# A change to a kernel

A Trainium2 kernel in Tile. Each change is traced through the code before it is run; then its result is given, and at the end why.

## The inputs

From the reference program:

~~~python
D_MODEL = 1024
BATCH = 1
SEQ = 256
DEPTH = 2
HEAD_DIM = 64
N_DIFF_HEADS = 4
DIFF_V_DIM = 2 * HEAD_DIM
DIFF_QK = N_DIFF_HEADS * 2 * HEAD_DIM
DIFF_WIDTH = N_DIFF_HEADS * DIFF_V_DIM
N_FOX_HEADS = 8
FOX_WIDTH = N_FOX_HEADS * HEAD_DIM
N_BUCKETS = 32
MAX_DISTANCE = 128
Q_BLOCK = 128
N_KEYS = 128
N_EXPERTS = N_KEYS * N_KEYS
PEER_HEADS = 8
PEER_TOPK = 16
PEER_QDIM = 256
PEER_HALF = PEER_QDIM // 2
TOKEN_BLOCK = 128
EPS = 1e-6
IN_SIZES = (DIFF_QK, DIFF_QK, DIFF_WIDTH, FOX_WIDTH, FOX_WIDTH, FOX_WIDTH, N_FOX_HEADS, D_MODEL, D_MODEL)
IN_WIDTH = sum(IN_SIZES)
CTX_LEN = 256
GRID_W = 64
N_MOD = 9
D_FF = 2816
FNET_GROUPS = 4
FNET_GROUP_DIM = 128
FNET_DIM = FNET_GROUPS * FNET_GROUP_DIM
NA_HEADS = 8
NA_HEAD_DIM = 64
NA_DIM = NA_HEADS * NA_HEAD_DIM
NA_KH = 8
NA_KW = 16
AB_IN_DIM = FNET_DIM + 3 * NA_DIM
AB_OUT_DIM = FNET_DIM + NA_DIM
MLA_HEADS = 8
MLA_NOPE = 128
MLA_ROPE = 64
MLA_V = 128
MLA_Q_RANK = 384
MLA_KV_RANK = 128
ROPE_BASE = 10000.0
def setup_inputs(seed=0):
    out = dict(first_inputs(seed))
    for name, value in second_inputs(seed + 1).items():
        if name != "x":
            out[name + "_2"] = value
    return out
def setup_inputs(seed=0):
    import zlib
    import numpy as np
    out = dict(_drawn_inputs(seed))
    spreads = {}
    factors = {'b_forget': 2.676,
     'diff_subln_g': 4.432,
     'norm2_g': 6.366,
     'final_norm_g': 2.815,
     'norm_g_2': 8.0,
     'ab_rpb_2': 8.0,
     'mla_g_q_2': 8.0,
     'mla_g_kv_2': 26.296,
     'final_g_2': 7.883}
    for name, (base, spread) in spreads.items():
        noise = np.random.default_rng([zlib.crc32(name.encode()), seed]).standard_normal(out[name].shape)
        drawn = base * np.exp(spread * noise) if base else spread * noise
        out[name] = __import__('jax').numpy.asarray(drawn.astype(out[name].dtype))
    for name, factor in factors.items():
        out[name] = (out[name] * factor).astype(out[name].dtype)
    return out
~~~

## The kernel

This version passes the check below. Parts that the changes do not touch are left out, as marked.

~~~python
import math
from contextlib import ExitStack
import concourse.bass as bass
import concourse.tile as tile
from concourse import mybir
F32 = mybir.dt.float32
F32R = mybir.dt.float32r
U32 = mybir.dt.uint32
AF = mybir.ActivationFunctionType
ALU = mybir.AluOpType
AX = mybir.AxisListType
NEG = -1.0e30
EPS = 1e-6
DEPTH = 2
DFF_CH = 22
ADA = dict(gate=5, norm2=0, na=9, ffn=3, mixe=3)
AHEAD, NAT, NAT0 = 17, 15, 10
SMB, SBB, PSM = 4, 4, (2, 1, 1)
MIXSPLIT = lambda nc, i: None
class Emit:
    def __init__(self, tc, ctx, a):
        self.tc, self.nc, self.ctx, self.a = tc, tc.nc, ctx, a
        nc = self.nc
        self.const = ctx.enter_context(tc.tile_pool(name="const", bufs=1))
        self.ring = ctx.enter_context(tc.tile_pool(name="ring", bufs=1))
        self.ps = ctx.enter_context(tc.tile_pool(name="psum", bufs=4, space=bass.MemoryType.PSUM))
        self.small = ctx.enter_context(tc.tile_pool(name="small", bufs=4))
    def sec(self, n):
        pass
    def phase_psum(self, es, name, **bufs):
        self.pp = es.enter_context(self.tc.tile_pool(name="ps_" + name, bufs=1, space=bass.MemoryType.PSUM,
                                                     reuse_waits="tile"))
        self.pbufs = bufs
    def psum(self, shape, tag):
        return self.pp.tile(shape, F32, tag=tag, name=tag, bufs=self.pbufs[tag])
    def psg(self, shape):
        return self.ps.tile(shape, F32, tag="A", name="A")
    def load(self, src, n):
        raw = self.ring.tile([128, 2048], F32, tag="raw", name="raw", bufs=3)
        self.nc.sync.dma_start(raw[:, :n], src)
        return raw
    def split(self, raw, n, eng=None):
        nc = self.nc
        hi = self.ring.tile([128, 2048], F32R, tag="hi", name="hi", bufs=2)
        lo = self.ring.tile([128, 2048], F32R, tag="lo", name="lo", bufs=2)
        for o in range(0, n, 1024):
            c = slice(o, min(n, o + 1024))
            nc.scalar.activation(hi[:, c], raw[:, c], AF.Copy)
            e = eng[o // 1024] if isinstance(eng, tuple) else eng or nc.vector
            e.tensor_tensor(lo[:, c], raw[:, c], hi[:, c].bitcast(F32), op=ALU.subtract)
        return hi, lo
    def weights(self, src, n, eng=None):
        return self.split(self.load(src, n), n, eng)
    def mm3(self, out, l, r, first, last):
        nc = self.nc
        nc.tensor.matmul(out, l[0], r[0], start=first, stop=False)
        nc.tensor.matmul(out, l[0], r[1], start=False, stop=False)
        nc.tensor.matmul(out, l[1], r[0], start=False, stop=last)
    def hilo(self, hi, lo, src):
        self.nc.scalar.activation(hi, src, AF.Copy)
        self.nc.vector.tensor_tensor(lo, src, hi.bitcast(F32), op=ALU.subtract)
    def rstd(self, ss, n, d):
        nc = self.nc
        m = self.small.tile([128, n], F32, tag="rm%d" % n, name="rm")
        nc.vector.tensor_scalar(m, ss, 1.0 / d, EPS, op0=ALU.mult, op1=ALU.add)
        r = self.small.tile([128, n], F32, tag="rr%d" % n, name="rr")
        nc.gpsimd.tensor_tensor(r, m, self.mhalf[:, :n], op=ALU.pow)
        return r
    def gbcast(self, pool, src, n, tag):
        t = pool.tile([128, n], F32, tag=tag, name=tag)
        self.nc.gpsimd.dma_start(t, src.partition_broadcast(128))
        return t
    def constants(self):
        nc, a, c = self.nc, self.a, self.const
        kp = c.tile([128, 364], F32, name="kpack")
# ... lines 76 to 83 left out
        self.iota = c.tile([128, 128], F32, name="iota")
        nc.gpsimd.iota(self.iota, pattern=[[1, 128]], base=0, channel_multiplier=0,
                       allow_small_or_imprecise_dtypes=True)
        self.ones = c.tile([128, 128], F32, name="ones")
        nc.vector.memset(self.ones, 1.0)
        self.mhalf = c.tile([128, 8], F32, name="mhalf")
        nc.vector.memset(self.mhalf, -0.5)
        self.mods = [c.tile([128, 72, 2], F32, name="mods%d" % l) for l in range(DEPTH)]
    def norm_tok(self, pool, X, g, hT, raw=None):
        nc = self.nc
        xg, dg = {}, []
        for tb in range(2):
            ss = []
            for b in range(2):
                c = slice(512 * b, 512 * b + 512)
                junk = pool.tile([128, 512], F32, tag="nsqj", name="nsqj", bufs=2)
                s_ = self.small.tile([128, 1], F32, tag="ss%d" % b, name="ss")
                nc.scalar.activation(junk, X[:, tb, c], AF.Square, accum_out=s_)
                ss.append(s_)
                xg[tb, b] = pool.tile([128, 512], F32, tag="njunk", name="xg", bufs=4)
                nc.vector.tensor_tensor(xg[tb, b], X[:, tb, c], g[:, c], op=ALU.mult)
            m0 = self.small.tile([128, 1], F32, tag="nm0", name="nm0")
            nc.vector.tensor_scalar(m0, ss[0], 1.0 / 1024, EPS, op0=ALU.mult, op1=ALU.add)
            m = self.small.tile([128, 1], F32, tag="nm1", name="nm1")
            nc.vector.tensor_scalar(m, ss[1], 1.0 / 1024, m0, op0=ALU.mult, op1=ALU.add)
            r = self.small.tile([128, 1], F32, tag="nr1", name="nr1")
            nc.gpsimd.tensor_tensor(r, m, self.mhalf[:, :1], op=ALU.pow)
            d = pool.tile([128, 128], F32, tag="ndiag", name="ndiag", bufs=2)
            nc.vector.tensor_scalar(d, self.ident, r, None, op0=ALU.mult)
            dg.append(d)
        for b in range(2):
            for tb in range(2):
                p = self.psg([128, 4, 128])
                for q in range(4):
                    nc.tensor.matmul(p[:, q, :], xg[tb, b][:, 128 * q:128 * q + 128], dg[tb], start=True, stop=True)
                sl = (slice(None), slice(4 * b, 4 * b + 4), slice(128 * tb, 128 * tb + 128))
                if hT is not None:
                    self.hilo(hT[0][sl], hT[1][sl], p)
                if raw is not None:
                    nc.vector.tensor_copy(raw[sl], p)
    def ada_setup(self):
        nc, a, c = self.nc, self.a, self.const
        self.ada_todo = [(l, nb) for l in range(DEPTH) for nb in range(18)]
        self.sc = c.tile([128, 8, 32], F32, name="adasc")
        nc.vector.memset(self.sc, 0.0)
        nc.scalar.activation(self.sc[:, :, 0:2], self.cv, AF.Silu)
    def ada(self, n):
        for _ in range(min(n, len(self.ada_todo))):
            self.ada_block(*self.ada_todo.pop(0))
    def ada_block(self, l, nb):
        nc, a = self.nc, self.a
        p = self.psg([128, 512])
        for kh in range(2):
            w = self.load(a["ada_w"][l, nb, kh], 2048)
            for cidx in range(4):
                nc.tensor.matmul(p[32 * cidx:32 * cidx + 32, :], self.sc[:, 4 * kh + cidx, :],
                                 w[:, 512 * cidx:512 * cidx + 512], start=kh == 0, stop=kh == 1,
                                 tile_position=(0, 32 * cidx))
        e = self.small.tile([128, 512], F32, tag="adae", name="adae", bufs=2)
        nc.scalar.activation(e, p, AF.Copy)
        p2 = self.psg([128, 4, 2])
        for q in range(4):
            nc.tensor.matmul(p2[:, q, :], e[:, 128 * q:128 * q + 128], self.adasel, start=True, stop=True)
        nc.vector.tensor_tensor(self.mods[l][:, 4 * nb:4 * nb + 4, :], p2,
                                self.adab[:, l, 4 * nb:4 * nb + 4].unsqueeze(2).to_broadcast([128, 4, 2]),
                                op=ALU.add)
    def softmax_rows(self, pool, ps, mask, nk, tag):
        nc = self.nc
        sb = pool.tile([128, 256], F32, tag=tag, name="sb", bufs=SBB)
        mx = pool.tile([128, 1], F32, tag="mx", name="mx", bufs=SMB)
        nc.vector.tensor_tensor_reduce(sb[:, :nk], ps, mask, 1.0, -3.0e38, ALU.add, ALU.max, mx)
        nm = pool.tile([128, 1], F32, tag="nm", name="nm", bufs=SMB)
        nc.vector.tensor_scalar(nm, mx, -1.0, None, op0=ALU.mult)
        s = pool.tile([128, 1], F32, tag="sm", name="sm", bufs=SMB)
        nc.scalar.activation(sb[:, :nk], sb[:, :nk], AF.Exp, bias=nm, accum_out=s)
        r = pool.tile([128, 1], F32, tag="sr", name="sr", bufs=SMB)
        nc.vector.reciprocal(r, s)
        return sb, r
    def mixer1(self, l, X):
        nc, a, tc = self.nc, self.a, self.tc
        lam_init = 0.8 - 0.6 * math.exp(-0.3 * l)
        with ExitStack() as es:
            P = es.enter_context(tc.tile_pool(name="mix%d" % l, bufs=1, reuse_waits="tile"))
            self.phase_psum(es, "mix%d" % l, S=PSM[0], T=PSM[1], Y=PSM[2])
            row = P.tile([128, 1424], F32, name="row")
            (nc.sync if l == 0 else nc.gpsimd).dma_start(row, a["mixrow"][l].partition_broadcast(128))
            g1, lam, subg, bfb = row[:, 0:1024], row[:, 1024:1280], row[:, 1280:1408], row[:, 1408:1424]
            pack = P.tile([128, 2560], F32, name="pack")
            nc.gpsimd.dma_start(pack, a["mixpack"][l])
            biasd = pack[:, 0:1536].rearrange("p (h k) -> p h k", h=4)
            maskf = pack[:, 1536:1920]
            tri = pack[:, 1920:2432].rearrange("p (b k) -> p b k", b=2)
            wffr = pack[:, 2432:2560].rearrange("p (k n) -> p k n", k=8)
            hT = (P.tile([128, 8, 256], F32R, name="hTh"), P.tile([128, 8, 256], F32R, name="hTl"))
            self.sec("m1norm")
            self.norm_tok(P, X, g1, hT)
            lp = P.tile([128, 2, 64], F32, name="lp")
            lv = lam.rearrange("p (a b d) -> p a b d", a=2, b=2)
            nc.vector.tensor_tensor(lp, lv[:, :, 0, :], lv[:, :, 1, :], op=ALU.mult)
            ls2 = P.tile([128, 2], F32, name="ls2")
            nc.vector.tensor_reduce(ls2, lp, axis=AX.X, op=ALU.add)
            nc.scalar.activation(ls2, ls2, AF.Exp)
            nlam = P.tile([128, 1], F32, name="nlam")
# ... lines 187 to 189 left out
            def fm_pair(i):
                w = self.weights(a["w_in_fm"][l, i], 2048, MIXSPLIT(nc, i))
                p = self.psg([128, 2, 256])
                for c in range(2):
                    for k in range(8):
                        o = (c * 8 + k) * 128
                        self.mm3(p[:, c, :], (w[0][:, o:o + 128], w[1][:, o:o + 128]),
                                 (hT[0][:, k, :], hT[1][:, k, :]), k == 0, k == 7)
                return p
            def tm_block(i):
                ps = [self.psg([128, 512]) for _ in range(2)]
                for kh in range(2):
                    w = self.weights(a["w_in_tm"][l, 2 * i + kh], 2048, MIXSPLIT(nc, 4 * i))
                    for tb in range(2):
                        for k4 in range(4):
                            k = 4 * kh + k4
                            ts = slice(128 * tb, 128 * tb + 128)
                            ws = slice(512 * k4, 512 * k4 + 512)
                            self.mm3(ps[tb], (hT[0][:, k, ts], hT[1][:, k, ts]), (w[0][:, ws], w[1][:, ws]),
                                     k == 0, k == 7)
                return ps
            qk = {}
            for nm in ("d", "f"):
                qT = P.tile([128, 4, 256], F32, name="qT" + nm)
                kP = P.tile([128, 4, 2, 256], F32, name="kP" + nm)
                nc.gpsimd.memset(kP[64:128, :, 0, :], 0.0)
                nc.gpsimd.memset(kP[0:64, :, 1, :], 0.0)
                qk[nm] = (qT, kP)
            vtok = {nm: P.tile([128, 2, 512], F32, name="v" + nm) for nm in ("d", "f")}
            self.sec("m1misc")
            def project(gi, nm):
# ... lines 221 to 225 left out
                for i in range(2):
                    p = fm_pair(4 * gi + 2 + i)
                    nc.vector.tensor_copy(kP[0:64, 2 * i:2 * i + 2, 0, :], p[0:64])
                    nc.vector.tensor_copy(kP[64:128, 2 * i:2 * i + 2, 1, :], p[64:128])
                ps = tm_block(gi)
                for tb in range(2):
                    nc.scalar.activation(vtok[nm][:, tb, :], ps[tb], AF.Copy)
            project(0, "d")
            wffh = P.tile([128, 8, 16], F32R, name="wffh")
            wffl = P.tile([128, 8, 16], F32R, name="wffl")
            self.hilo(wffh, wffl, wffr)
            pf = self.psum([128, 2, 16], "Y")
            for tb in range(2):
                for k in range(8):
                    ts = slice(128 * tb, 128 * tb + 128)
                    self.mm3(pf[:, tb, :], (hT[0][:, k, ts], hT[1][:, k, ts]),
                             (wffh[:, k, :], wffl[:, k, :]), k == 0, k == 7)
            sh = [128, 2, 16]
            z = P.tile(sh, F32, name="fz")
            nc.vector.tensor_tensor(z, pf, bfb.unsqueeze(1).to_broadcast(sh), op=ALU.add)
            az = P.tile(sh, F32, name="faz")
            nc.vector.scalar_tensor_tensor(az, z, -1.0, z, op0=ALU.mult, op1=ALU.max)
            ez = P.tile(sh, F32, name="fez")
            nc.scalar.activation(ez, az, AF.Exp, scale=-1.0)
            u1 = P.tile(sh, F32, name="fu1")
            nc.vector.tensor_scalar(u1, ez, 1.0, None, op0=ALU.add)
            d1 = P.tile(sh, F32, name="fd1")
            nc.vector.tensor_scalar(d1, u1, -1.0, None, op0=ALU.add)
            nc.vector.tensor_tensor(d1, ez, d1, op=ALU.subtract)
            ru = P.tile(sh, F32, name="fru")
            nc.vector.reciprocal(ru, u1)
            nc.vector.tensor_tensor(d1, d1, ru, op=ALU.mult)
            lu = P.tile(sh, F32, name="flu")
            nc.scalar.activation(lu, u1, AF.Ln)
            nc.vector.tensor_tensor(lu, lu, d1, op=ALU.add)
            lsg = P.tile([128, 2, 128], F32, name="flsg")
            nc.gpsimd.memset(lsg, 0.0)
            nc.vector.scalar_tensor_tensor(lsg[:, :, 0:16], z, 0.0, lu, op0=ALU.min, op1=ALU.subtract)
            pc = self.psum([128, 256], "Y")
            for tb in range(2):
                nc.tensor.matmul(pc, lsg[:, tb, :], tri[:, tb, :], start=tb == 0, stop=tb == 1)
            cT = P.tile([128, 256], F32, name="fcT")
            nc.scalar.activation(cT, pc, AF.Copy)
            yf = (P.tile([128, 4, 256], F32R, name="yfh"), P.tile([128, 4, 256], F32R, name="yfl"))
            yd = (P.tile([128, 4, 256], F32R, name="ydh"), P.tile([128, 4, 256], F32R, name="ydl"))
            self.sec("diff")
            qT, kP = qk["d"]
            for tb in range(2):
                nk = 128 * (tb + 1)
                ts = slice(128 * tb, 128 * tb + 128)
                po = self.psum([128, 4, 128], "Y")
                for h in range(4):
                    mk = biasd[:, h, 128 * tb:128 * tb + nk] if tb else biasd[:, h, 0:128]
                    p = self.psum([128, 2, 256], "S")
                    e = []
                    for m in range(2):
# ... lines 282 to 284 left out
                    nr = P.tile([128, 1], F32, tag="nr", name="nr", bufs=SMB)
# ... lines 286 to 288 left out
                    nc.vector.scalar_tensor_tensor(w[:, :nk], w[:, :nk], e[0][1], e[1][0][:, :nk],
                                                   op0=ALU.mult, op1=ALU.add)
                    pt = self.psum([128, 2, 128], "T")
                    for kb in range(tb + 1):
                        nc.tensor.transpose(pt[:, kb, :], w[:, 128 * kb:128 * kb + 128], self.ident)
                    wT = P.tile([128, 2, 128], F32, tag="wT", name="wT", bufs=4)
# ... lines 295 to 298 left out
                o = P.tile([128, 4, 128], F32, tag="njunk", name="do", bufs=4)
                nc.scalar.activation(o, po, AF.Copy)
                sq = P.tile([128, 4, 128], F32, tag="njunk", name="dsq", bufs=4)
                nc.vector.tensor_tensor(sq, o, o, op=ALU.mult)
                ss = self.small.tile([128, 4], F32, tag="ss4", name="ss4")
# ... lines 304 to 306 left out
                nc.vector.tensor_tensor(o, o, subg.unsqueeze(1).to_broadcast([128, 4, 128]), op=ALU.mult)
                pt = self.psum([128, 4, 128], "T")
                for h in range(4):
                    nc.tensor.transpose(pt[:, h, :], o[:, h, :], self.ident)
# ... lines 311 to 314 left out
            for tb in range(2):
                nk = 128 * (tb + 1)
                ts = slice(128 * tb, 128 * tb + 128)
                mk = maskf[:, 128 * tb:128 * tb + nk] if tb else maskf[:, 0:128]
                py = self.psum([128, 4, 128], "Y")
                for h in range(8):
                    p = self.psum([128, 256], "S")
                    dl = P.tile([128, 128], F32, tag="fdl", name="fdl", bufs=3)
                    nc.vector.tensor_scalar(dl, cT[:, ts], self.fsel[:, 0:1], self.fsel[:, 2 + h:3 + h],
                                            op0=ALU.mult, op1=ALU.add)
                    dr = P.tile([128, 256], F32, tag="fdr", name="fdr", bufs=3)
# ... lines 326 to 330 left out
                    nc.vector.tensor_scalar(sb[:, :nk], sb[:, :nk], r, None, op0=ALU.mult)
                    pt = self.psum([128, 2, 128], "T")
                    for kb in range(tb + 1):
                        nc.tensor.transpose(pt[:, kb, :], sb[:, 128 * kb:128 * kb + 128], self.ident)
                    wT = P.tile([128, 2, 128], F32, tag="wT", name="wT", bufs=4)
# ... lines 336 to 342 left out
            gab = P.tile([128, 16, 256], F32, name="gab")
            for i in range(8):
                p = fm_pair(8 + i)
                nc.vector.tensor_copy(gab[:, 2 * i:2 * i + 2, :], p)
                if i >= 8 - ADA["gate"]:
                    self.ada(1)
            for i in range(4):
                nc.scalar.activation(gab[:, 4 * i:4 * i + 4, :], gab[:, 4 * i:4 * i + 4, :], AF.Sigmoid)
            self.sec("do")
            mg = (P.tile([128, 8, 256], F32R, name="hTh"), P.tile([128, 8, 256], F32R, name="hTl"))
            td = P.tile([128, 8, 256], F32, name="kPd")
            for j, (nm, y) in enumerate((("w_do", yd), ("w_fo", yf))):
                for half in range(2):
                    w = self.weights(a[nm][l, half], 2048)
                    for q in range(0, 4, 2):
                        m = 4 * half + q
                        p = self.psg([128, 2, 256])
                        for z in range(2):
                            for k in range(4):
# ... lines 362 to 366 left out
                        else:
                            t = P.tile([128, 2, 256], F32, tag="mt", name="mt", bufs=2)
# ... lines 369 to 372 left out
            for dh in range(2):
                ps = [self.psg([128, 512]) for _ in range(2)]
                for kh in range(2):
                    w = self.weights(a["w_out"][l, 2 * dh + kh], 2048)
                    for tb in range(2):
                        ts = slice(128 * tb, 128 * tb + 128)
                        for k4 in range(4):
                            k = 4 * kh + k4
                            ws = slice(512 * k4, 512 * k4 + 512)
                            self.mm3(ps[tb], (mg[0][:, k, ts], mg[1][:, k, ts]), (w[0][:, ws], w[1][:, ws]),
                                     k == 0, k == 7)
                for tb in range(2):
                    xs = X[:, tb, 512 * dh:512 * dh + 512]
                    nc.vector.tensor_tensor(xs, ps[tb], xs, op=ALU.add)
    def peer(self, l, X, native_pairs, ahead):
        nc, a, tc = self.nc, self.a, self.tc
        with ExitStack() as es:
            P = es.enter_context(tc.tile_pool(name="peer%d" % l, bufs=1, reuse_waits="tile"))
            self.phase_psum(es, "peer%d" % l, S=1, T=1, U=2)
            hT = (P.tile([128, 8, 256], F32R, name="phTh"), P.tile([128, 8, 256], F32R, name="phTl"))
            idxT = P.tile([128, 3, 256], F32, name="idxT")
            def u_pair(pi):
                raw = self.load(a["expert_u"][l, pi], 2048)
                p = self.psum([128, 2, 256], "U")
                nat = pi < native_pairs
                if not nat:
                    w = self.split(raw, 2048)
                for c in range(2):
                    for k in range(8):
                        o = (c * 8 + k) * 128
                        if nat:
                            nc.tensor.matmul(p[:, c, :], raw[:, o:o + 128], hF[:, k, :], start=k == 0, stop=k == 7)
                        else:
                            self.mm3(p[:, c, :], (w[0][:, o:o + 128], w[1][:, o:o + 128]),
                                     (hT[0][:, k, :], hT[1][:, k, :]), k == 0, k == 7)
                act = P.tile([128, 2, 256], F32, tag="act", name="act", bufs=ahead)
                nc.scalar.activation(act, p, AF.Gelu)
                return act
            acts = {}
            hF = P.tile([128, 8, 256], F32, name="phF")
            with ExitStack() as es2:
                Q = es2.enter_context(tc.tile_pool(name="topk%d" % l, bufs=1, reuse_waits="tile"))
                g2 = self.gbcast(Q, a["norm2_g"][l], 1024, "g2")
                skT = Q.tile([128, 2, 128], F32, name="skT")
                nc.gpsimd.dma_start(skT, a["sub_keysT"][l])
                self.sec("norm2")
                self.norm_tok(Q, X, g2, hT)
                self.ada(ADA["norm2"])
                self.sec("query")
                S = [Q.tile([128, 16, 128], F32, name="S%d" % tb) for tb in range(2)]
                for i in range(8):
                    w = self.weights(a["w_query"][l, i], 2048, nc.gpsimd)
                    p = self.psg([128, 2, 256])
                    for c in range(2):
                        for k in range(8):
                            o = (c * 8 + k) * 128
                            self.mm3(p[:, c, :], (w[0][:, o:o + 128], w[1][:, o:o + 128]),
                                     (hT[0][:, k, :], hT[1][:, k, :]), k == 0, k == 7)
                    qT = Q.tile([128, 2, 256], F32, tag="qT", name="qT", bufs=2)
                    nc.scalar.activation(qT, p, AF.Copy)
                    p2 = self.psum([128, 2, 2, 128], "S")
                    for tb in range(2):
                        for c in range(2):
                            nc.tensor.matmul(p2[:, tb, c, :], qT[:, c, 128 * tb:128 * tb + 128], skT[:, c, :],
                                             start=True, stop=True)
                    for tb in range(2):
                        nc.scalar.activation(S[tb][:, 2 * i:2 * i + 2, :], p2[:, tb], AF.Copy)
                for b in range(2):
                    ks = slice(4 * b, 4 * b + 4)
                    nc.gpsimd.tensor_tensor(hF[:, ks, :], hT[0][:, ks, :].bitcast(F32), hT[1][:, ks, :].bitcast(F32),
                                            op=ALU.add)
                self.sec("nat0")
                for pi in range(NAT0):
                    acts[pi] = u_pair(pi)
                if l == DEPTH - 1:
                    while self.ada_todo and self.ada_todo[0][0] == 0:
                        self.ada(1)
                self.sec("topk")
                for tb in range(2):
                    V = Q.tile([128, 8, 2, 16], F32, tag="V", name="V", bufs=2)
                    I = Q.tile([128, 8, 2, 16], U32, tag="I", name="I", bufs=2)
                    for hp in range(16):
# ... lines 455 to 458 left out
                        s2 = Q.tile([128, 128], F32, tag="s2", name="s2", bufs=3)
# ... lines 460 to 462 left out
                    If = Q.tile([128, 8, 2, 16], F32, tag="If", name="If", bufs=2)
                    nc.vector.tensor_copy(If, I)
                    C = Q.tile([128, 8, 112], F32, tag="C", name="C", bufs=2)
                    for o, x0, nx, ny in ((0, 0, 4, 16), (64, 4, 12, 4)):
                        sh = [128, 8, nx, ny]
                        nc.vector.tensor_tensor(
                            C[:, :, o:o + nx * ny].rearrange("p h (x y) -> p h x y", x=nx),
                            V[:, :, 0, x0:x0 + nx].unsqueeze(3).to_broadcast(sh),
                            V[:, :, 1, 0:ny].unsqueeze(2).to_broadcast(sh), op=ALU.add)
                    B = Q.tile([128, 8, 16], F32, tag="B", name="B", bufs=2)
                    J = Q.tile([128, 8, 16], U32, tag="J", name="J", bufs=2)
                    for h in range(8):
                        nc.vector.max(B[:, h, 0:8], C[:, h, :])
                        nc.vector.max_index(J[:, h, 0:8], B[:, h, 0:8], C[:, h, :])
                        c2 = Q.tile([128, 112], F32, tag="c2", name="c2", bufs=3)
# ... lines 478 to 480 left out
                    ge = Q.tile([128, 8, 16], F32, tag="ge", name="ge", bufs=2)
                    nc.vector.tensor_tensor(ge, B, B[:, :, 0:1].to_broadcast([128, 8, 16]), op=ALU.subtract)
                    nc.scalar.activation(ge, ge, AF.Exp)
                    gs = self.small.tile([128, 8], F32, tag="gs", name="gs")
# ... lines 485 to 487 left out
                    sel = self.lookup(Q, J, If)
                    pt = self.psum([128, 3, 128], "T")
                    for z, t in enumerate((sel[0], sel[1], ge.rearrange("p h k -> p (h k)"))):
                        nc.tensor.transpose(pt[:, z, :], t, self.ident)
                    nc.scalar.activation(idxT[:, :, 128 * tb:128 * tb + 128], pt, AF.Copy)
            gpool = es.enter_context(tc.tile_pool(name="g%d" % l, bufs=1, reuse_waits="tile"))
            with ExitStack() as es2:
                Q = es2.enter_context(tc.tile_pool(name="gb%d" % l, bufs=1, reuse_waits="tile"))
                G = {}
                for gi in range(2):
                    G[gi] = gpool.tile([128, 32, 32, 8], F32, tag="G", name="G", bufs=2)
                self.sec("gbuild")
                for t0 in range(0, 256, 8):
                    st = Q.tile([128, 2, 32, 8], F32, tag="gst", name="gst", bufs=2)
                    tag = "lo" if (t0 // 8) % 2 else "hi"
                    oh = self.ring.tile([128, 2, 8, 128], F32, tag=tag, name="oh", bufs=2)
                    for hf in range(2):
                        sh = [128, 4, 128]
                        tt = t0 + 4 * hf
                        io = self.iota.unsqueeze(1).to_broadcast(sh)
                        oj, oi = oh[:, 0, 4 * hf:4 * hf + 4, :], oh[:, 1, 4 * hf:4 * hf + 4, :]
                        nc.vector.tensor_tensor(oj, io, idxT[:, 1, tt:tt + 4].unsqueeze(2).to_broadcast(sh),
                                                op=ALU.is_equal)
                        nc.vector.tensor_tensor(oi, io, idxT[:, 0, tt:tt + 4].unsqueeze(2).to_broadcast(sh),
                                                op=ALU.is_equal)
                        ng = 3 if hf else 2
                        sh2 = [128, ng, 128]
                        nc.gpsimd.tensor_tensor(oi[:, 0:ng, :], oi[:, 0:ng, :],
                                                idxT[:, 2, tt:tt + ng].unsqueeze(2).to_broadcast(sh2), op=ALU.mult)
                        for t in range(ng, 4):
                            nc.scalar.activation(oi[:, t, :], oi[:, t, :], AF.Copy, scale=idxT[:, 2, tt + t:tt + t + 1])
                        pg = self.psg([128, 4, 128])
                        for t in range(4):
                            nc.tensor.matmul(pg[:, t, :], oj[:, t, :], oi[:, t, :], start=True, stop=True)
# ... lines 522 to 529 left out
                self.sec("nat1")
                for pi in range(NAT0, native_pairs):
                    acts[pi] = u_pair(pi)
            self.sec("u2")
            for pi in range(native_pairs, min(ahead, 64)):
                acts[pi] = u_pair(pi)
            self.sec("pmain")
            acc = [[self.psg([128, 512]) for _ in range(2)] for _ in range(2)]
            R = es.enter_context(tc.tile_pool(name="pc%d" % l, bufs=2, reuse_waits="tile"))
            for pi in range(64):
                gi, go = divmod(2 * pi, 32)
                if gi >= 2 and go == 0:
                    gt = gpool.tile([128, 32, 32, 8], F32, tag="G", name="G", bufs=2)
                    nc.sync.dma_start(gt, self.gdram[l][gi - 2])
                    G[gi] = gt
                act = acts.pop(pi)
                av = act.rearrange("p c (g t) -> p c g t", t=8)
                nc.vector.tensor_tensor(av, av, G[gi][:, :, go:go + 2, :].rearrange("p g c t -> p c g t"), op=ALU.mult)
                ch = R.tile([128, 2, 256], F32R, tag="ch", name="ch")
                cl = R.tile([128, 2, 256], F32R, tag="cl", name="cl")
                self.hilo(ch, cl, act)
                w = self.weights(a["expert_v"][l, pi], 2048)
                for c in range(2):
                    for tb in range(2):
                        ts = slice(128 * tb, 128 * tb + 128)
                        for dh in range(2):
                            ws = slice(1024 * c + 512 * dh, 1024 * c + 512 * dh + 512)
                            self.mm3(acc[tb][dh], (ch[:, c, ts], cl[:, c, ts]), (w[0][:, ws], w[1][:, ws]),
                                     pi == 0 and c == 0, pi == 63 and c == 1)
                if pi + ahead < 64:
                    acts[pi + ahead] = u_pair(pi + ahead)
            for tb in range(2):
                for dh in range(2):
                    xs = X[:, tb, 512 * dh:512 * dh + 512]
                    nc.vector.tensor_tensor(xs, acc[tb][dh], xs, op=ALU.add)
    def lookup(self, Q, J, If):
        nc = self.nc
        Jv = J.rearrange("p h k -> p (h k)")
        D = Q.tile([128, 4, 128], U32, tag="D", name="D", bufs=2)
# ... lines 569 to 572 left out
        Df = Q.tile([128, 4, 128], F32, tag="Df", name="Df", bufs=2)
        nc.vector.tensor_copy(Df, D)
        nc.vector.tensor_scalar(Df[:, 2, :], Df[:, 2, :], 4.0, None, op0=ALU.add)
        Jf = Q.tile([128, 128], F32, tag="Jf", name="Jf", bufs=2)
        nc.vector.tensor_copy(Jf, Jv)
        nc.vector.tensor_scalar(Jf, Jf, 64.0, None, op0=ALU.is_ge)
        x = Q.tile([128, 2, 128], F32, tag="xy", name="xy", bufs=2)
# ... lines 580 to 582 left out
        sel = []
        sh = [128, 8, 16, 16]
        for z in range(2):
            eq = self.ring.tile(sh, F32, tag=("hi", "lo")[z], name="eq", bufs=2)
            nc.vector.tensor_tensor(eq.rearrange("p h k r -> p (h k) r"),
                                    x[:, z, :].unsqueeze(2).to_broadcast([128, 128, 16]),
                                    self.iota[:, 0:16].unsqueeze(1).to_broadcast([128, 128, 16]), op=ALU.is_equal)
            nc.gpsimd.tensor_tensor(eq, eq, If[:, :, z, :].unsqueeze(2).to_broadcast(sh), op=ALU.mult)
            t = Q.tile([128, 128], F32, tag="sel%d" % z, name="sel", bufs=2)
            nc.vector.tensor_reduce(t, eq.rearrange("p h k r -> p (h k) r"), axis=AX.X, op=ALU.add)
            sel.append(t)
        return sel
    def norm_fm(self, pool, XT, vs, gs, sh, hT):
        nc = self.nc
        for v in vs:
            cs = slice(256 * v, 256 * v + 256)
            for k in range(8):
                sq = self.np_.tile([128, 256], F32, tag="nsq", name="nsq", bufs=4)
# ... lines 601 to 603 left out
                else:
                    nacc = self.np_.tile([128, 256], F32, tag="nsq", name="nacc", bufs=4)
# ... lines 606 to 608 left out
            for k in range(8):
                xr = self.np_.tile([128, 256], F32, tag="nxr", name="nxr", bufs=2)
                nc.vector.tensor_tensor(xr, XT[:, k, cs], rb, op=ALU.mult)
                t = self.np_.tile([128, 256], F32, tag="nt", name="nt", bufs=3)
                nc.scalar.activation(t, xr, AF.Identity, scale=gs[:, k, v:v + 1], bias=sh[:, k, v:v + 1])
                self.hilo(hT[0][:, k, cs], hT[1][:, k, cs], t)
    def rstd_bcast(self, pool, sqs, d):
        nc = self.nc
        pss = self.psum([128, 2, 2], "T")
        n = len(sqs)
        for b in range(2):
# ... lines 620 to 622 left out
        r = self.rstd(pss[:, :, 0], 2, d)
        prb = self.psum([128, 256], "Y")
        for b in range(2):
            dg = self.np_.tile([128, 128], F32, tag="ndg", name="ndg", bufs=2)
# ... lines 627 to 629 left out
    def ffn(self, l, f, XT, hT, n):
        nc, a, tc = self.nc, self.a, self.tc
        with ExitStack() as es:
            P = es.enter_context(tc.tile_pool(name="ffn%d%d" % (l, f), bufs=1, reuse_waits="tile"))
            self.phase_psum(es, "ffn%d%d" % (l, f), D=2, T=1, Y=1)
            vs = (0, 1) if n == 512 else (0,)
            md = self.mods[l]
            i0 = 6 * f
            while self.ada_todo and self.ada_todo[0][0] <= l:
                self.ada(1)
            gs, sh, gt = self.mod_cols(P, l, i0, 2 * f, 0.5)
            self.norm_fm(P, XT, vs, gs, sh, hT)
            self.ada(ADA["ffn"])
            for half in range(2):
                ah = P.tile([128, 11, n], F32R, tag="ah", name="ah")
                al = P.tile([128, 11, n], F32R, tag="al", name="al")
                for j in range(11):
                    w = self.weights(a["ffn_gu"][l, f, 11 * half + j], 2048)
                    pp = [self.psg([128, n]) for _ in range(2)]
                    for z in range(2):
                        for k in range(8):
# ... lines 651 to 653 left out
                    s = P.tile([128, n], F32, tag="fs", name="fs", bufs=2)
                    nc.scalar.activation(s, pp[0], AF.Silu)
                    t = P.tile([128, n], F32, tag="ft", name="ft", bufs=2)
                    nc.vector.tensor_tensor(t, pp[1], s, op=ALU.mult)
                    self.hilo(ah[:, j, :], al[:, j, :], t)
                for m in range(8):
                    w = self.weights(a["ffn_dn"][l, f, half, m], 11 * 128)
                    p = self.psum([128, n], "D")
                    for j in range(11):
                        self.mm3(p, (w[0][:, 128 * j:128 * j + 128], w[1][:, 128 * j:128 * j + 128]),
                                 (ah[:, j, :], al[:, j, :]), j == 0, j == 10)
                    self.residual(XT, m, p, gt, vs)
    def residual(self, XT, m, p, gt, vs):
        for v in vs:
            cs = slice(256 * v, 256 * v + 256)
            self.nc.vector.scalar_tensor_tensor(XT[:, m, cs], p[:, cs], gt[:, m, v:v + 1], XT[:, m, cs],
                                                op0=ALU.mult, op1=ALU.add)
    def mod_cols(self, P, l, i0, gi, gscale):
        nc = self.nc
        md = self.mods[l]
        sh = md[:, 8 * i0:8 * i0 + 8, :]
        gs = self.np_.tile([128, 8, 2], F32, tag="gs", name="gs", bufs=2)
        nc.vector.scalar_tensor_tensor(gs, md[:, 8 * (i0 + 1):8 * (i0 + 2), :], 1.0,
# ... lines 677 to 679 left out
        if gscale != 1.0:
            g2 = self.np_.tile([128, 8, 2], F32, tag="gt", name="gt", bufs=2)
            nc.vector.tensor_scalar(g2, gt, gscale, None, op0=ALU.mult)
            gt = g2
        return gs, sh, gt
    def fm_chunk(self, p, w, c, K, hT, n, cstride=None):
        for k in range(K):
            o = (c * K + k) * 128
            self.mm3(p, (w[0][:, o:o + 128], w[1][:, o:o + 128]), (hT[0][:, k, :n], hT[1][:, k, :n]),
                     k == 0, k == K - 1)
    def attn_probs(self, P, p, nk, scale, bias=None):
        nc = self.nc
        sb = P.tile([128, 512], F32, tag="pe", name="pe", bufs=3)
        mx = P.tile([128, 1], F32, tag="mx", name="mx", bufs=SMB)
        nm = P.tile([128, 1], F32, tag="nm", name="nm", bufs=SMB)
        s = P.tile([128, 1], F32, tag="sm", name="sm", bufs=SMB)
# ... lines 696 to 699 left out
        else:
            m0 = P.tile([128, 1], F32, tag="m0", name="m0")
# ... lines 702 to 704 left out
            s2 = P.tile([128, 1], F32, tag="sm2", name="sm2")
# ... lines 706 to 708 left out
        r = P.tile([128, 1], F32, tag="sr", name="sr", bufs=SMB)
# ... lines 710 to 712 left out
    def probs_T(self, PT, sb, nkb, qb):
        nc = self.nc
        pt = self.psum([128, 4, 128], "T")
        for kb in range(nkb):
            nc.tensor.transpose(pt[:, kb, :], sb[:, 128 * kb:128 * kb + 128], self.ident)
        nc.scalar.activation(PT[:, :nkb, 128 * qb:128 * qb + 128], pt[:, :nkb, :], AF.Copy)
    def mixer_even(self, l, XT, hT):
        nc, a, tc = self.nc, self.a, self.tc
        with ExitStack() as es:
            P = es.enter_context(tc.tile_pool(name="mixe", bufs=1, reuse_waits="tile"))
            self.phase_psum(es, "mixe", S=2, T=1, Y=1)
            gs, sh, gt = self.mod_cols(P, l, 3, 1, 1.0)
            self.norm_fm(P, XT, (0, 1), gs, sh, hT)
            self.ada(ADA["mixe"])
            dft = P.tile([128, 1280], F32, name="dft")
            nc.gpsimd.dma_start(dft, a["k_dft"])
            dftd = dft[:, 0:256]
            dftn = dft[:, 256:1280].rearrange("p (z b n) -> p z b n", z=2, b=2)
            uT = P.tile([128, 4, 512], F32, name="uT")
            qT = P.tile([128, 4, 512], F32, name="nqT")
            kP = P.tile([128, 4, 2, 512], F32, name="nkP")
            nc.gpsimd.memset(kP[64:128, :, 0, :], 0.0)
            nc.gpsimd.memset(kP[0:64, :, 1, :], 0.0)
            v = P.tile([128, 4, 512], F32, name="nv")
            for i in range(6):
                w = self.weights(a["ab_in_fm"][i], 2048)
                for c in range(2):
                    p = self.psg([128, 512])
                    self.fm_chunk(p, w, c, 8, hT, 512)
                    j = (2 * i + c) % 4
                    if i < 2:
                        nc.scalar.activation(uT[:, j, :], p, AF.Copy)
                    elif i < 4:
                        nc.scalar.activation(qT[:, j, :], p, AF.Copy, scale=0.125)
                    else:
                        nc.vector.tensor_copy(kP[0:64, j, 0, :], p[0:64])
                        nc.vector.tensor_copy(kP[64:128, j, 1, :], p[64:128])
            pv = [self.psg([128, 512]) for _ in range(4)]
            for kh in range(2):
                w = self.weights(a["ab_in_v"][kh], 2048)
                for tb in range(4):
                    ts = slice(128 * tb, 128 * tb + 128)
# ... lines 755 to 762 left out
            for g in range(4):
                rt = P.tile([128, 4, 256], F32, tag="rt", name="rt", bufs=2)
                for nb in range(4):
                    p = self.psg([128, 256])
                    nc.tensor.matmul(p, uT[:, g, 128 * nb:128 * nb + 128], dftd, start=True, stop=True)
                    nc.vector.tensor_copy(rt[:, nb, :], p)
                p = self.psg([128, 2, 256])
                for s_ in range(2):
                    for j in range(4):
                        nb, z = divmod(j, 2)
                        nc.tensor.matmul(p[:, s_, :], rt[:, 2 * s_ + nb, 128 * z:128 * z + 128], dftn[:, z, nb, :],
                                         start=j == 0, stop=j == 3)
                yy = p.rearrange("p s n -> p (s n)")
                self.hilo(y[0][:, g, :], y[1][:, g, :], yy)
            self.ada(ADA["na"])
            for c in range(4):
                bias = P.tile([128, 2, 2, 256], F32, tag="nab", name="nab", bufs=2)
# ... lines 780 to 782 left out
                for hh in range(2):
                    h = 2 * c + hh
                    o = 64 * hh
                    PT = P.tile([128, 4, 256], F32, tag="PT", name="PT", bufs=2)
# ... lines 787 to 794 left out
                    PT = P.tile([128, 4, 256], F32, tag="PT", name="PT", bufs=2)
# ... lines 796 to 813 left out
    def rms_split(self, P, ch, nch, n, g, d, dst):
        nc = self.nc
        for b in range(n // 256):
            cs = slice(256 * b, 256 * b + 256)
            sqs = []
            for k in range(nch):
                sq = self.np_.tile([128, 256], F32, tag="nsq", name="nsq", bufs=4)
# ... lines 821 to 823 left out
            for k in range(nch):
                t = self.np_.tile([128, 256], F32, tag="nt", name="nt", bufs=3)
                nc.vector.scalar_tensor_tensor(t, ch[:, k, cs], g[:, k:k + 1], rb, op0=ALU.mult, op1=ALU.mult)
                self.hilo(dst[0][:, k, cs], dst[1][:, k, cs], t)
    def mixer_odd(self, l, XT, hT):
        nc, a, tc = self.nc, self.a, self.tc
        scale = 192.0 ** -0.5
        with ExitStack() as es:
            P = es.enter_context(tc.tile_pool(name="mixo", bufs=1, reuse_waits="tile"))
# ... lines 833 to 835 left out
            mp = P.tile([128, 644], F32, name="mlapack")
# ... lines 837 to 840 left out
            zq = P.tile([128, 3, 256], F32, name="zq")
            zkv = P.tile([128, 1, 512], F32, name="zkv")
            zr = P.tile([128, 512], F32, name="zr")
# ... lines 844 to 852 left out
            cq = (P.tile([128, 3, 256], F32R, name="cqh"), P.tile([128, 3, 256], F32R, name="cql"))
            ckv = (P.tile([128, 1, 512], F32R, name="ckvh"), P.tile([128, 1, 512], F32R, name="ckvl"))
            self.rms_split(P, zkv, 1, 512, gq[:, 3:4], 128, ckv)
            self.rms_split(P, zq, 3, 256, gq[:, 0:3], 384, cq)
            kr = P.tile([128, 2, 512], F32, name="krP")
            nc.gpsimd.memset(kr[64:128, 0, :], 0.0)
            nc.gpsimd.memset(kr[0:64, 1, :], 0.0)
            def rot(dst, src):
                p = self.psum([128, 256], "S")
                nc.tensor.matmul(p, perm, src, start=True, stop=True)
                t = self.np_.tile([128, 256], F32, tag="nsq", name="rott", bufs=4)
                nc.vector.tensor_tensor(t, p, rope[:, 1, :], op=ALU.mult)
                nc.vector.tensor_tensor(dst, src, rope[:, 0, :], op=ALU.mult)
                nc.vector.tensor_tensor(dst, dst, t, op=ALU.add)
            zl = P.tile([128, 256], F32, name="zl")
# ... lines 868 to 872 left out
            kn = P.tile([128, 8, 512], F32, name="kn")
            v = P.tile([128, 4, 1024], F32, name="mv")
            qn = P.tile([128, 8, 256], F32, name="qn")
            qr = P.tile([128, 4, 256], F32, name="qr")
# ... lines 877 to 889 left out
            for i in range(3):
                w = self.weights(a["mla_uq"][i], 1536)
                for c in range(4):
# ... lines 893 to 897 left out
                    else:
                        t = self.np_.tile([128, 256], F32, tag="nt", name="qrr", bufs=3)
# ... lines 900 to 902 left out
            for h in range(8):
                PT = P.tile([128, 4, 256], F32, tag="PT", name="PT", bufs=2)
# ... lines 905 to 921 left out
    def run(self):
        nc, a, tc, ctx = self.nc, self.a, self.tc, self.ctx
        dpool = ctx.enter_context(tc.tile_pool(name="gdram", bufs=1, space=bass.MemoryType.DRAM))
        self.gdram = [dpool.tile([2, 128, 32, 32, 8], F32, name="gd%d" % l) for l in range(DEPTH)]
        with ExitStack() as es:
            P = es.enter_context(tc.tile_pool(name="x", bufs=1))
            X = P.tile([128, 2, 1024], F32, name="X")
# ... lines 929 to 935 left out
            xt_pool = ctx.enter_context(tc.tile_pool(name="xt", bufs=1, side="right"))
            XT = xt_pool.tile([128, 8, 512], F32, name="XT")
            nc.gpsimd.dma_start(XT[:, :, 256:512], a["ctxT"])
            with ExitStack() as es2:
                N = es2.enter_context(tc.tile_pool(name="fin1", bufs=1, reuse_waits="tile"))
                fg = self.gbcast(N, a["final_norm_g"], 1024, "fg")
                self.norm_tok(N, X, fg, None, XT)
        H = ctx.enter_context(tc.tile_pool(name="h2", bufs=1))
        self.np_ = ctx.enter_context(tc.tile_pool(name="n2", bufs=1))
        def hbuf():
            return (H.tile([128, 8, 512], F32R, tag="h2h", name="h2h"), H.tile([128, 8, 512], F32R, tag="h2l", name="h2l"))
# ... lines 947 to 950 left out
        with ExitStack() as es:
            P = es.enter_context(tc.tile_pool(name="fin2", bufs=1, reuse_waits="tile"))
# ... lines 953 to 955 left out
            for k in range(8):
                sq = self.np_.tile([128, 256], F32, tag="nsq", name="nsq", bufs=4)
# ... lines 958 to 960 left out
                else:
                    nacc = self.np_.tile([128, 256], F32, tag="nsq", name="nacc", bufs=4)
# ... lines 963 to 965 left out
            o = P.tile([128, 8, 256], F32, name="o")
# ... lines 967 to 970 left out
def prep(inp):
    import numpy as np
    f = np.float32
    A = {}
    g = {k: np.asarray(v) for k, v in inp.items()}
    def fm(w):
        K, M = w.shape[0] // 128, w.shape[1] // 128
        t = w.reshape(K, 128, M // 2, 2, 128).transpose(2, 1, 3, 0, 4)
        return np.ascontiguousarray(t).reshape(M // 2, 128, 2 * K * 128)
    def tm(w):
        n = w.shape[1] // 512
        t = w.reshape(2, 4, 128, n, 512).transpose(3, 0, 2, 1, 4)
        return np.ascontiguousarray(t).reshape(2 * n, 128, 2048)
# ... lines 984 to 997 left out
        A[n] = g[n]
# ... lines 999 to 1056 left out
    nb = np.where(ok[None], g["ab_rpb_2"][0][:, ri, ci], f(NEG)).astype(f)
# ... lines 1058 to 1091 left out
def fm4(np, w):
    t = w.reshape(4, 128, 2, 4, 128).transpose(2, 1, 3, 0, 4)
    return np.ascontiguousarray(t).reshape(2, 128, 2048)
def kernel(**inputs):
# ... lines 1096 to 1100 left out
    a = {k[3:]: nc.dram_tensor(k, v.shape, mybir.dt.from_np(v.dtype), kind="ExternalInput").ap()
         for k, v in arrays.items()}
    a["out"] = nc.dram_tensor("out", (1024, 256), F32, kind="ExternalOutput").ap()
# ... lines 1104 to 1108 left out
~~~

## The check

Each version is built for the chip and then run in the instruction-level simulator with its race detector on. The run must end, and the outputs must be finite and agree with the reference within bounds. A version can fail by a data race, a semaphore race, a deadlock, NaN or inf, wrong values, a read of memory that it has not written, or a refusal by the build. The simulator fills memory that was never written with NaN and refuses most reads of bytes that still belong to an earlier tile. Tile gives a tile its slot at its first write; tiles of one tag take their slots in the order in which the code first writes them, while other ready work may be reordered; a deadlock over slots is found when the kernel is built.

## Change 1, to the kernel above

~~~diff
--- before.py
+++ after.py
@@ -13,9 +13,10 @@
 EPS = 1e-6
 DEPTH = 2
 DFF_CH = 22
-ADA = dict(gate=5, norm2=0, na=9, ffn=3, mixe=3)
+ADA = dict(main=6, gate=5, norm2=1, na=9, ffn=3, mixe=3)
 AHEAD, NAT, NAT0 = 17, 15, 10
 SMB, SBB, PSM = 4, 4, (2, 1, 1)
+QSPLIT = lambda nc, i: nc.gpsimd if i >= 2 else None
 MIXSPLIT = lambda nc, i: None
 class Emit:
     def __init__(self, tc, ctx, a):
@@ -421,7 +422,7 @@
                 self.sec("query")
                 S = [Q.tile([128, 16, 128], F32, name="S%d" % tb) for tb in range(2)]
                 for i in range(8):
-                    w = self.weights(a["w_query"][l, i], 2048, nc.gpsimd)
+                    w = self.weights(a["w_query"][l, i], 2048, QSPLIT(nc, i))
                     p = self.psg([128, 2, 256])
                     for c in range(2):
                         for k in range(8):
@@ -556,6 +557,8 @@
                             ws = slice(1024 * c + 512 * dh, 1024 * c + 512 * dh + 512)
                             self.mm3(acc[tb][dh], (ch[:, c, ts], cl[:, c, ts]), (w[0][:, ws], w[1][:, ws]),
                                      pi == 0 and c == 0, pi == 63 and c == 1)
+                if pi % ADA["main"] == ADA["main"] - 1 and l < DEPTH - 1:
+                    self.ada(1)
                 if pi + ahead < 64:
                     acts[pi + ahead] = u_pair(pi + ahead)
             for tb in range(2):
~~~

### Trace

1. The hunks in order.
- `ADA` gains `main=6`, and `norm2` goes from 0 to 1. `self.ada(ADA["norm2"])` in `peer` now emits one `ada_block` per layer. It touches ring tag `raw`, PSUM tag `A`, small tag `adae` and `mods[l]`.
- `QSPLIT` is a new lambda that returns `nc.gpsimd` for i >= 2, else None.
- The query loop passes `QSPLIT(nc, i)` to `weights`. This changes the engine that writes ring tag `lo` for i = 0, 1.
- The `pmain` loop calls `self.ada(1)` when `pi % 6 == 5` and `l < DEPTH - 1`. It touches `raw`, `A`, `adae`, `mods`, beside the live `acc` tiles.

2. QSPLIT. In `split`, `e = ... else eng or nc.vector`, so None selects VectorE for i = 0, 1, and i = 2..7 stay on GpSimd. Is the operand set legal on VectorE? `tensor_tensor(lo[:, c], raw[:, c], hi[:, c].bitcast(F32))` has all three operands in SBUF, 128 partitions from partition 0, so both inputs start in the same quadrant. `raw` is written by the DMA in `load` and `hi` by the activation two lines above. The VectorE neighbours ahead of it in the code are the `hilo` subtracts of `norm_tok` and the final add of the new ada block, none of which waits on the query loop. The values are the same fp32 subtract.

3. `norm2=1`. The block runs after `self.norm_tok(Q, X, g2, hT)` and before the query loop. Are slots of tag `A` free there? `self.ps` has `bufs=4`. `norm_tok` takes four `p` tiles, each released after its `hilo`. `ada_block` takes `p` ([128, 512] fp32, 2048 bytes, one bank), released after `activation(e, p, AF.Copy)`, then `p2`, released after the add into `mods`. Each release depends only on earlier lines, so the query tiles follow without a cycle. `self.sc` is written in `ada_setup`; `adasel` and `adab` are set in left-out lines.

4. How many blocks remain in `ada_todo` when `pmain` of layer 0 starts? The list holds 2 × 18 = 36 entries. The printed calls before that point are five in `mixer1` (i = 3..7, from `i >= 8 - ADA["gate"]`) and one from step 3. The drain `while self.ada_todo and self.ada_todo[0][0] == 0` runs only for `l == DEPTH - 1`. That leaves 30. Parts of `run` and `mixer1` are left out. The printed drain in layer 1 and the later `ADA` counts presuppose entries remaining. So `min(n, len(self.ada_todo))` is 1 at pi = 5, and a block is emitted.

5. The `pmain` slots. `acc = [[self.psg([128, 512]) for _ in range(2)] for _ in range(2)]` makes four tiles of tag `A`, each one bank. At pi = 0, c = 0, the `mm3` calls write `acc[0][0]`, `acc[0][1]`, `acc[1][0]`, `acc[1][1]` in turn, so all four slots are taken in the first trip. Their last readers are `tensor_tensor(xs, acc[tb][dh], xs, op=ALU.add)` after the loop, which need the matmuls of pi = 63. In trips 0..4 nothing else asks for `A`: `u_pair` uses `self.psum(..., "U")` from the phase pool (S=1, T=1, U=2, the other four banks).

6. Trip pi = 5: 5 % 6 = 5 and l = 0 < 1, so `ada_block` runs. `p = self.psg([128, 512])` is a fifth tile of tag `A`. Its first matmul needs a slot, which comes only when one `acc` tile is released after pi = 63. Could the block simply slip to the end of the loop? The same happens at pi = 11, 17, ..., 59, ten blocks in all. The question is whether trips 6..63 can finish while the block waits.

7. The `raw` ring has `bufs=3`. The block's two `self.load(a["ada_w"][l, nb, kh], 2048)` calls take two `raw` slots, and their only readers are the matmuls into `p`, which wait for an `A` slot. Tiles of one tag are first written in code order, so these two loads land before the load in `u_pair(22)` that follows. One slot is left, and it cycles through `u_pair(22)`, `expert_v` of pi = 6, and onward to pi = 11. At pi = 11 the second block's kh = 0 load takes that third slot, and its readers wait for `A` too. Its kh = 1 load then has no slot, and neither has `u_pair(28)` nor the `expert_v` load of pi = 12. The cycle closes: `expert_v[12]` waits for `raw`, `raw` waits for the ada matmuls, these wait for an `A` slot, and `acc` waits for the matmuls of pi = 12..63.

8. Remaining places. No new tag or shape is added, so SBUF and PSUM totals do not grow. For l = 1 the condition is false. Each `mods[l]` slice is still written once, and `ffn` drains the list up to its layer before `mod_cols`.

9. Weighing. Steps 2 and 3 close. The cycle of step 7 is set by code order and slot counts, so it holds on every schedule, and a deadlock over slots is found at build, before any value is computed. The one dependence is a non-empty `ada_todo` at pi = 5 and pi = 11, which the printed calls leave at 30 and 29 entries. The forecast is a deadlock.

Verdict before the run: it deadlocks (chance of passing: 4 in 100).

### Result

The version deadlocked.

~~~text
DeadlockException: Deadlock detected!
Tile G_9614 (needed by I-9615, InstDMACopy from kernel.py::544) is waiting for a slot of tag 'G' (without tag= or offset=, a tile's tag is its name) of pool 'g0' (bufs=2); all of that tag's slots are held by G_3735, G_8072.
Tile A_5412 (needed by I-5415, InstMatmult from kernel.py::140) is waiting for a slot of tag 'A' (without tag= or offset=, a tile's tag is its name) of pool 'psum' (bufs=4); all of that tag's slots are held by A_4888, A_4889, A_4890, A_4891.
Tile raw_6016 (needed by I-6017, InstDMACopy from kernel.py::41) is waiting for a slot of tag 'raw' (without tag= or offset=, a tile's tag is its name) of pool 'ring' (bufs=3); all of that tag's slots are held by raw_5413, raw_5419, raw_6010.
Tile ch_6282 (needed by I-6284, InstActivation from kernel.py::61) is waiting for a slot of tag 'ch' (without tag= or offset=, a tile's tag is its name) of pool 'pc0' (bufs=2); all of that tag's slots are held by ch_6090, ch_6186.
If the tiles on a line above must be live at the same time, raise bufs= for their tag or give some of them another tag.
  line 1107, in kernel: with tile.TileContext(nc, schedule_with_timeline_sim=True) as tc, ExitStack() as ctx:
~~~

## Trying a fix

Steps 5 to 7 found it. A_5412 is the pi = 5 block's p; A_4888 to A_4891 are acc. raw_5413, raw_5419 and raw_6010 are ada loads, raw_6016 the second block's kh = 1 load. The blocks need PSUM outside tag A; S and T are idle in pmain.

~~~diff
--- before.py
+++ after.py
@@ -129,10 +129,11 @@
         nc.vector.memset(self.sc, 0.0)
         nc.scalar.activation(self.sc[:, :, 0:2], self.cv, AF.Silu)
-    def ada(self, n):
+    def ada(self, n, phase=False):
         for _ in range(min(n, len(self.ada_todo))):
-            self.ada_block(*self.ada_todo.pop(0))
-    def ada_block(self, l, nb):
+            l, nb = self.ada_todo.pop(0)
+            self.ada_block(l, nb, phase)
+    def ada_block(self, l, nb, phase=False):
         nc, a = self.nc, self.a
-        p = self.psg([128, 512])
+        p = self.psum([128, 512], "S") if phase else self.psg([128, 512])
         for kh in range(2):
             w = self.load(a["ada_w"][l, nb, kh], 2048)
@@ -143,5 +144,5 @@
         e = self.small.tile([128, 512], F32, tag="adae", name="adae", bufs=2)
         nc.scalar.activation(e, p, AF.Copy)
-        p2 = self.psg([128, 4, 2])
+        p2 = self.psum([128, 4, 2], "T") if phase else self.psg([128, 4, 2])
         for q in range(4):
             nc.tensor.matmul(p2[:, q, :], e[:, 128 * q:128 * q + 128], self.adasel, start=True, stop=True)
@@ -559,5 +560,5 @@
                                      pi == 0 and c == 0, pi == 63 and c == 1)
                 if pi % ADA["main"] == ADA["main"] - 1 and l < DEPTH - 1:
-                    self.ada(1)
+                    self.ada(1, True)
                 if pi + ahead < 64:
                     acts[pi + ahead] = u_pair(pi + ahead)
~~~

In pmain, p takes tag S and p2 tag T, whose last tiles are released in the query loop and topk. Each block's matmuls then free its raw slots without waiting for acc. Each tile fits one bank, so the total stays at eight banks. The ten blocks leave 20 entries, which later calls still drain. The remaining risk is a fault hidden behind the deadlock, such as a race in a left-out line or the moved query split; it weighs little. Chance of passing: 91 in 100.

The patched version passed the check.

The run confirms that the patch cures the fault: ten ada blocks stay in the `pmain` loop, no longer depending on `acc`, and no order beyond the single "S" and "T" slots is added. It gives up no part of the change, and no printed place needs the same mend. The count of 20 entries rests on left-out parts. `QSPLIT` and `norm2=1` passed only together with the rest; nothing was run on a chip.

## Why change 1 failed

The rule, from the code and the message: a slot returns only after its tile's last use (for `acc`, its last reader), so a tile requested inside a loop from a tag whose slots are all held until the loop ends must wait for that end. It deadlocks when the loop in turn needs something that the waiting work holds, here the `raw` slots. Before the change `ada_block` was called only outside the life of `acc`, where every tile of tag `A` had readers that did not wait for the loop.

On a chip. The build stops while the instructions are being ordered, so no program exists and nothing reaches a chip.

The trace in hindsight. Steps 5 to 7 decided it, and they hold: the fifth request for tag `A` and the exhausted `raw` ring are what the message shows. Step 4's count of 30 and step 9's 29 rested on left-out parts of `run` and `mixer1`. The deadlock settles that doubt as far as it matters, since blocks were emitted inside the loop. Steps 2 and 3 agree with the pass of the patched version, which keeps `QSPLIT` and `norm2=1`, though neither was tested alone.

To carry over. When a helper call is added inside an accumulation loop, list every pool tag the helper allocates and count how many slots of each tag are held by accumulators until the loop ends. If none is free, follow the helper's other tiles to see whether they starve a ring that the loop itself needs.
